# A change to a kernel

A Trainium2 kernel in Tile. Each change is traced through the code before it is run; then its result is given, and at the end why.

## The inputs

From the reference program:

~~~python
D_MODEL = 1024
BATCH = 1
SEQ = 2048
DEPTH = 2
HEAD_DIM = 64
N_Q_HEADS = 8
N_KV_HEADS = 2
Q_PER_KV = N_Q_HEADS // N_KV_HEADS
ATTN_WIDTH = N_Q_HEADS * HEAD_DIM
KV_WIDTH = N_KV_HEADS * HEAD_DIM
WINDOW = 128
ATTN_BLOCK = 128
ROPE_DIM = HEAD_DIM // 4
ROPE_THETA = 500000.0
N_SG_GROUPS = 8
SG_GROUP_DIM = 64
SG_WIDTH = N_SG_GROUPS * SG_GROUP_DIM
SG_CHUNK = 128
EVEN_GATE_WIDTH = ATTN_WIDTH + SG_WIDTH
EVEN_SPLITS = tuple(int(s) for s in np.cumsum([ATTN_WIDTH, KV_WIDTH, KV_WIDTH, SG_WIDTH, SG_WIDTH]))
EVEN_IN_WIDTH = EVEN_SPLITS[-1] + EVEN_GATE_WIDTH
RNN_WIDTH = D_MODEL
RNN_HEADS = 8
RNN_HEAD_DIM = RNN_WIDTH // RNN_HEADS
CONV_WIDTH = 4
CONV_PAD = (2, 1)
RG_LRU_C = 8.0
ODD_IN_WIDTH = 2 * RNN_WIDTH
N_EVEN = (DEPTH + 1) // 2
N_ODD = DEPTH // 2
DEEPNORM_ALPHA = (2 * DEPTH) ** 0.25
DEEPNORM_BETA = (8 * DEPTH) ** -0.25
LN_EPS = 1e-5
NEG_INF = -1e30
kernel_name = "hybrid_swa_gmlp_rglru_deepnorm_encoder"
_first_inputs = setup_inputs
~~~

The reference program's inputs, by name, type and shape:

~~~text
x: float32 [1, 2048, 1024]
c: float32 [1, 1024]
positions: int32 [1, 2048]
ada_w: float32 [2, 1024, 3072]
ada_b: float32 [2, 3072]
ln_g: float32 [2, 1024]
ln_b: float32 [2, 1024]
ev_w_in: float32 [1, 1024, 2816]
ev_w_out: float32 [1, 1024, 1024]
ev_sink: float32 [1, 8]
ev_sg_ln_g: float32 [1, 512]
ev_sg_ln_b: float32 [1, 512]
ev_sg_w: float32 [1, 8, 128, 128]
ev_sg_b: float32 [1, 8, 128]
od_w_in: float32 [1, 1024, 2048]
od_conv_w: float32 [1, 4, 1024]
od_conv_b: float32 [1, 1024]
od_w_a: float32 [1, 2, 8, 128, 128]
od_b_a: float32 [1, 2, 1024]
od_w_x: float32 [1, 2, 8, 128, 128]
od_b_x: float32 [1, 2, 1024]
od_lam: float32 [1, 2, 1024]
od_w_out: float32 [1, 1024, 1024]
~~~

## The kernel

This version passes the check below. Parts that the changes do not touch are left out, as marked.

~~~python
from contextlib import ExitStack
import concourse.bass as bass
import concourse.tile as tile
from concourse import mybir
from concourse._compat import with_exitstack
F32 = mybir.dt.float32
F32R = mybir.dt.float32r
I32 = mybir.dt.int32
AF = mybir.ActivationFunctionType
ALU = mybir.AluOpType
AX = mybir.AxisListType
PSUM = bass.MemoryType.PSUM
DRAM = bass.MemoryType.DRAM
S = 2048
D = 1024
KD = D // 128
C = 512
NT = S // C
ALPHA = 4.0 ** 0.25
EPS = 1e-5
BIG = 8e30
INV_FREQ = (1.0, 0.1939227432012558, 0.03760603070259094, 0.007292664609849453, 0.0014142135623842478,
            0.00027424818836152554, 5.3182957344688475e-05, 1.0313385246263351e-05)
PI = 3.14159265358979323846
PI_CLAMP = 3.1415925
BATCH = 2
NEL = 5
PE_FROM = 14
XH = 1
XB = 2
# ... lines 31 to 72 left out
):
    nc = tc.nc
    act = nc.scalar.activation
    tt = nc.vector.tensor_tensor
    ts = nc.vector.tensor_scalar
    stt = nc.vector.scalar_tensor_tensor
    load = nc.sync.dma_start
    store = nc.sync.dma_start
    xs = x[0]
    left = nc.default_side
    right = "right" if left == "left" else "left"
    def pool(stack, name, side=None, bufs=1, space=None):
        kw = {} if space is None else {"space": space}
        if side is not None:
            kw["side"] = side
        return stack.enter_context(tc.tile_pool(name=name, bufs=bufs, reuse_waits="tile", **kw))
    const = pool(ctx, "const")
    dram = ctx.enter_context(tc.tile_pool(name="scratch", bufs=1, space=DRAM))
    h_d = []
    o_d = []
    for t in range(NT):
        h_d.append([])
        for i in range(2):
            hd = dram.tile([128, KD, C], F32, name=f"h_d{t}_{i}")
            h_d[t].append(hd)
        od = dram.tile([128, 4, C], F32, name=f"o_d{t}")
        o_d.append(od)
    x1_d = dram.tile([S, D], F32, name="x1_d")
    y_d = dram.tile([128, KD, S], F32, name="y_d")
    b_d = dram.tile([128, KD, S], F32, name="b_d")
    wo_d = []
    for i in range(16):
        wd = dram.tile([128, 2, C], F32, name=f"wo_d{i}")
        wo_d.append(wd)
    w_d = []
    for i in range(40):
        wd = dram.tile([128, 2, C], F32, name=f"w_d{i}")
        w_d.append(wd)
    ident = const.tile([128, 128], F32, name="ident")
    ident_r = const.tile([128, 128], F32R, name="ident_r")
    ones = const.tile([128, 128], F32, name="ones")
    nhalf = const.tile([128, 8], F32, name="nhalf")
    cond = const.tile([128, KD], F32, name="cond")
    vcol0 = const.tile([128, 56], F32, name="vcol0")
    vcol1 = const.tile([128, 88], F32, name="vcol1")
    shift = const.tile([128, 2, KD], F32, name="shift")
    scale = const.tile([128, 2, KD], F32, name="scale")
    psp = const.tile([128, 16], F32, name="psp")
    nsp = const.tile([128, 16], F32, name="nsp")
    hbx = const.tile([128, 16], F32, name="hbx")
    carry_f = const.tile([128, KD], F32, name="carry_f")
    halo_x = const.tile([128, KD, 4], F32, name="halo_x")
    halo_g = const.tile([128, KD, 2], F32, name="halo_g")
    first_h = const.tile([128, NT, KD], F32, name="first_h")
    first_a = const.tile([128, NT, KD], F32, name="first_a")
    def rsqrt_eps(dst, src, mul):
        n = dst.shape[-1]
        nc.gpsimd.tensor_scalar(out=dst, in0=src, scalar1=mul, scalar2=EPS, op0=ALU.mult, op1=ALU.add)
        nc.gpsimd.tensor_tensor(out=dst, in0=dst, in1=nhalf[:, 0:n], op=ALU.pow)
    def split(hi, lo, src):
        act(out=hi, in_=src, func=AF.Copy)
        tt(out=lo, in0=src, in1=hi.bitcast(F32), op=ALU.subtract)
    def mm3(ps, ahi, alo, bhi, blo, first, last):
        nc.tensor.matmul(ps, lhsT=ahi, rhs=bhi, start=first, stop=False)
        nc.tensor.matmul(ps, lhsT=ahi, rhs=blo, start=False, stop=False)
        nc.tensor.matmul(ps, lhsT=alo, rhs=bhi, start=False, stop=last)
    def bank(p, tag, shape=(128, C)):
        t = p.tile(list(shape), F32, tag=tag, name=tag)
        return t
    def modulation(mp, pp, tag, layer, part, n, gate=None):
        c0 = part * D + n * C
        acc = mp.tile([128, C], F32, tag="macc", bufs=2, name="macc")
        m = mp.m
        for k2 in range(KD // m):
            aw = mp.tile([128, m, C], F32, tag=tag, name="aw")
            load(out=aw, in_=ada_w[layer, k2 * m * 128:(k2 + 1) * m * 128, c0:c0 + C].rearrange(
                "(j p) n -> p j n", p=128))
            for j in range(m):
                k = m * k2 + j
                if k == 0:
                    ts(out=acc, in0=aw[:, j], scalar1=cond[:, 0:1], scalar2=None, op0=ALU.mult)
                else:
                    stt(out=acc, in0=aw[:, j], scalar=cond[:, k:k + 1], in1=acc, op0=ALU.mult, op1=ALU.add)
        ps = bank(*pp)
        if part == 2:
            brow = mp.tile([1, C], F32, tag="brow", bufs=1, name="brow")
            load(out=brow, in_=ada_b[layer:layer + 1, c0:c0 + C])
            tt(out=acc[0:1, :], in0=acc[0:1, :], in1=brow, op=ALU.add)
            nc.tensor.matmul(ps, lhsT=ones, rhs=acc, start=True, stop=True)
            act(out=gate[:, n * C:n * C + C], in_=ps, func=AF.Copy)
            return
        if layer == 0:
            pr, ks = slice(0, 128), slice(4 * n, 4 * n + 4)
            parts = acc.rearrange("p (k m) -> p k m", k=4)
        else:
            pr, ks = slice(64 * n, 64 * n + 64), slice(0, 8)
            parts = mp.tile([128, 8, 64], F32, tag="parts", bufs=1, name="parts")
            for a in range(2):
                nc.vector.tensor_copy(parts[:, :, 32 * a:32 * a + 32],
                                      acc[:, 256 * a:256 * a + 256].rearrange("p (k q) -> p k q", k=8))
        w = ks.stop - ks.start
        for k in range(w):
            nc.tensor.matmul(ps[pr, k:k + 1], lhsT=parts[:, k], rhs=ones[:, 0:1], start=True, stop=True)
        dst = (shift, scale)[part][pr, layer, ks]
        v0 = layer * 24 + part * 8
        bias = vcol0[pr, v0 + ks.start:v0 + ks.stop]
        if part == 1:
            stt(out=dst, in0=ps[pr, 0:w], scalar=1.0, in1=bias, op0=ALU.add, op1=ALU.add)
        else:
            tt(out=dst, in0=ps[pr, 0:w], in1=bias, op=ALU.add)
# ... lines 183 to 194 left out
    posi = st.tile([16, 128], I32, name="posi")
    load(out=posi, in_=positions.rearrange("o (b p) -> (o b) p", p=128))
    crow = st.tile([8, 128], F32, name="crow")
    load(out=crow, in_=c.rearrange("o (k p) -> (o k) p", p=128))
    nc.gpsimd.memset(ones, 1.0)
    nc.gpsimd.affine_select(out=ident, in_=ones, pattern=[[-1, 128]], compare_op=ALU.is_equal, fill=0.0,
                            base=0, channel_multiplier=1)
    nc.gpsimd.memset(nhalf, -0.5)
    vrow0 = st.tile([56, 128], F32, name="vrow0")
# ... lines 204 to 210 left out
    nsink = ap.tile([128, 8], F32, name="nsink")
# ... lines 212 to 215 left out
    class Ring:
        def __init__(self, p, q, tag, bufs, m):
            self.p, self.q, self.t, self.b, self.m = p, q, tag, bufs, m
        def tile(self, shape, dt, tag=None, bufs=None, name=None):
            if tag == "aw":
                r = self.p.tile(shape, dt, tag=self.t, bufs=self.b, name=name)
            else:
                r = self.q.tile(shape, dt, tag=tag, bufs=1, name=name)
            return r
    cos_t = ap.tile([128, 16, 8], F32, name="cos_t")
    sin_t = ap.tile([128, 16, 8], F32, name="sin_t")
    mask = ap.tile([128, 384], F32, name="mask")
    posf = st.tile([16, 128], F32, name="posf")
    nc.vector.tensor_copy(posf, posi)
    ps = bank(px, "px")
    nc.tensor.transpose(ps[:, 0:16], posf, ident[0:16, 0:16])
    ang = st.tile([128, 16, 8], F32, name="ang")
    for i in range(8):
        ts(out=ang[:, :, i], in0=ps[:, 0:16], scalar1=INV_FREQ[i], scalar2=None, op0=ALU.mult)
    angl = st.tile([128, 16, 8], F32, name="angl")
    turn = st.tile([128, 16, 8], F32, name="turn")
    tmp = st.tile([128, 16, 8], F32, name="tmp")
    nc.gpsimd.memset(angl, 0.0)
    magic = 12582912.0
    for lev in (1 << 20, 1 << 10, 1):
        ts(out=turn, in0=ang, scalar1=1.0 / (2.0 * PI * lev), scalar2=magic, op0=ALU.mult, op1=ALU.add)
        ts(out=turn, in0=turn, scalar1=-magic, scalar2=None, op0=ALU.add)
        for i, piece in enumerate(two_pi_pieces(lev)):
            dst = ang if i < 2 else angl
            stt(out=dst, in0=turn, scalar=-piece, in1=dst, op0=ALU.mult, op1=ALU.add)
    tt(out=ang, in0=ang, in1=angl, op=ALU.add)
    ts(out=turn, in0=ang, scalar1=PI, scalar2=-2.0 * PI, op0=ALU.is_gt, op1=ALU.mult)
    ts(out=tmp, in0=ang, scalar1=-PI, scalar2=2.0 * PI, op0=ALU.is_lt, op1=ALU.mult)
    tt(out=ang, in0=ang, in1=turn, op=ALU.add)
    tt(out=ang, in0=ang, in1=tmp, op=ALU.add)
    ts(out=ang, in0=ang, scalar1=PI_CLAMP, scalar2=-PI_CLAMP, op0=ALU.min, op1=ALU.max)
    act(out=sin_t, in_=ang, func=AF.Sin)
    stt(out=turn, in0=ang, scalar=-1.0, in1=ang, op0=ALU.mult, op1=ALU.max)
    ts(out=turn, in0=turn, scalar1=-1.0, scalar2=PI / 2.0, op0=ALU.mult, op1=ALU.add)
    act(out=cos_t, in_=turn, func=AF.Sin)
# ... lines 256 to 266 left out
    def k_place(n, p):
        if n not in kTs:
            kTs[n] = ap.tile([128, 4, 768], F32R, tag="kT", bufs=2, name="kT")
        return kTs[n][:, :, p * 128:p * 128 + 128]
    vts = {}
    NB = S // 128
# ... lines 273 to 275 left out
    def build(u, part=range(4)):
        t, uu = divmod(u, 2)
        hT = hTs.setdefault(u, ([], []))
        for k2 in part:
            xp = jp.tile([128, 2, 256], F32, tag="xp", bufs=2, name="xp")
            load(out=xp, in_=xs[u * 256:u * 256 + 256, k2 * 256:k2 * 256 + 256].rearrange("(b p) f -> p b f", p=128))
            hi = jp.tile([128, 2, 256], F32R, tag="act", bufs=18, name="hhi")
            lo = jp.tile([128, 2, 256], F32R, tag="act", bufs=18, name="hlo")
# ... lines 284 to 287 left out
            h = jp.tile([128, 2, 256], F32, tag="hm", bufs=2, name="hm")
            for j in range(2):
                k = 2 * k2 + j
                act(out=h[:, j], in_=ps[:, j], func=AF.Identity, scale=scale[:, 0, k:k + 1],
                    bias=shift[:, 0, k:k + 1])
            split(hi, lo, h)
            for j in range(2):
                hT[0].append(hi[:, j])
                hT[1].append(lo[:, j])
            for d, r in zip(h_d[t], (hi, lo)):
                store(out=d[:, 2 * k2:2 * k2 + 2, uu * 256:uu * 256 + 256], in_=r.bitcast(F32))
    def project(blk):
# ... lines 300 to 310 left out
        qk = ap.tile([128, 10, 64], F32, tag="qk", bufs=4, name="qk")
        qkb[blk] = qk
        act(out=qk[:, 8:10, :], in_=pk[:, 0:128].rearrange("p (h d) -> p h d", h=2), func=AF.Copy)
        vt = ap.tile([128, 128], F32, tag="vt", bufs=7, name="vt")
# ... lines 315 to 317 left out
        rot = ap.tile([128, 4, 10, 8], F32, tag="rot", bufs=2, name="rot")
# ... lines 319 to 331 left out
        ks = ap.tile([128, 4, 128], F32R, tag="ks", bufs=2, name="ks")
# ... lines 333 to 335 left out
        tt(out=ks[:, 2:4, :].rearrange("p k (u d) -> p k u d", u=2),
           in0=kf[:, :, None, :].to_broadcast([128, 2, 2, 64]), in1=kd.bitcast(F32), op=ALU.subtract)
# ... lines 338 to 348 left out
    def window(blk):
        lo_b = max(blk - 1, 0)
        return lo_b, min(blk + 2, NB) - lo_b
    def scores(blk):
# ... lines 353 to 355 left out
        W = nb * 128
# ... lines 357 to 360 left out
        qs = ap.tile([128, 8, 128], F32R, tag="qs", bufs=1, name="qs")
        qt = ap.tile([128, 8, 128], F32R, tag="qT", bufs=2, name="qT")
        nm = ap.tile([128, 8], F32, tag="nm", bufs=2, name="nm")
        rs = ap.tile([128, 8], F32, tag="rs", bufs=2, name="rs")
        es = ap.tile([128, 8], F32, tag="es", bufs=2, name="es")
        P = ap.tile([128, 8, 384], F32, tag="P", bufs=3, name="P")
# ... lines 367 to 395 left out
        T = (tail[-1] if tail and blk % 2 else tq).tile([128, 12, 256], F32, tag="T", bufs=1, name="T")
# ... lines 397 to 420 left out
    def values(blk):
# ... lines 422 to 430 left out
        o = ap.tile([128, 4, 128], F32, tag="oq", bufs=1, name="oq")
# ... lines 432 to 437 left out
    def split_w(ks):
        for k in ks:
            raw = st.tile([128, 768], F32, tag="raw", bufs=2, name="raw")
            load(out=raw, in_=ev_w_in[0, k * 128:k * 128 + 128, 0:768])
            split(wqh[:, k], wql[:, k], raw)
    wqh = jp.tile([128, KD, 768], F32R, name="wqh")
    wql = jp.tile([128, KD, 768], F32R, name="wql")
# ... lines 445 to 467 left out
    def act_pair():
        hi = cp.tile([128, 2, C], F32R, tag="act", bufs=12, name="ahi")
        lo = cp.tile([128, 2, C], F32R, tag="act", bufs=12, name="alo")
        return hi, lo
    def load_hT(t):
        hT = ([], [])
        for k2 in range(4):
            hi, lo = act_pair()
            nc.sync.dma_start(out=hi.bitcast(F32), in_=h_d[t][0][:, 2 * k2:2 * k2 + 2, :])
            nc.sync.dma_start(out=lo.bitcast(F32), in_=h_d[t][1][:, 2 * k2:2 * k2 + 2, :])
            for j in range(2):
                hT[0].append(hi[:, j])
                hT[1].append(lo[:, j])
        return hT
    pja = pool(sp, "pja", right, bufs=2, space=PSUM)
    def early_unit(c0, k):
        raw = ap.tile([128, C], F32, tag="qk", bufs=4, name="raw0")
        load(out=raw, in_=ev_w_in[0, k * 128:k * 128 + 128, c0:c0 + C])
        hl = cp.tile([128, 2, C], F32R, tag="hl", bufs=8, name="hl")
        split(hl[:, 0], hl[:, 1], raw)
        return hl
# ... lines 489 to 502 left out
    def after(ins, preds):
        for p in preds:
            tc.add_manual_dep(ins.ins, p.ins.name,
                              mybir.DependencyInfo(mybir.DependencyClass.NoSync, mybir.DependencyReason.DATA),
                              reason="table order")
    def wunit(srcs, perm=False):
        raw = tp.tile([128, C], F32, tag="raw", bufs=3, name="raw")
        for dst, src in srcs(raw):
            r = load(out=dst, in_=src)
        hl = cp.tile([128, 2, C], F32R, tag="hl", bufs=8, name="hl")
# ... lines 513 to 523 left out
    def banks():
        if turn is None:
            return [bank(pj, "pj") for _ in range(4)]
        r = []
        for _ in range(4):
            r.append(bank(*((pja, "pja"), (px, "px"), (pjb, "pjb"))[turn[0] % 6 // 2]))
            turn[0] += 1
        return r
    def job_cm(unit, hT):
        ps = banks()
        for k in range(KD):
            hl = unit(k)
            for i in range(4):
                sl = slice(i * 128, i * 128 + 128)
                mm3(ps[i], hl[:, 0, sl], hl[:, 1, sl], hT[0][k], hT[1][k], k == 0, k == KD - 1)
        return ps
    def job_tm(unit, hT, order=range(KD)):
        ps = banks()
        for i, k in enumerate(order):
            hl = unit(k)
            for b in range(4):
                sl = slice(b * 128, b * 128 + 128)
                mm3(ps[b], hT[0][k][:, sl], hT[1][k][:, sl], hl[:, 0], hl[:, 1], i == 0, i == KD - 1)
        return ps
    def norm_rows(p, z, dst, g_bc, b_bc, parts=1):
        st6 = p.tile([128, 2, 6], F32, tag="st6", bufs=2, name="st6")
        for n in range(2):
            nc.vector.bn_stats(st6[:, n, :], z[:, n * C:n * C + C])
        mv = p.tile([128, 2], F32, tag="mv", bufs=2, name="mv")
        nc.vector.bn_aggr(mv, st6.rearrange("p a b -> p (a b)"))
        rstd = p.tile([128, 1], F32, tag="rstd", bufs=2, name="rstd")
# ... lines 555 to 564 left out
    g_bc = bp.tile([128, D], F32, name="g_bc")
    b_bc = bp.tile([128, D], F32, name="b_bc")
    gate0 = bp.tile([128, D], F32, name="gate0")
    gate1 = bp.tile([128, D], F32, name="gate1")
    gates = (gate0, gate1)
    load(out=g_bc, in_=ln_g[0:1, :].broadcast_to([128, D]))
    load(out=b_bc, in_=ln_b[0:1, :].broadcast_to([128, D]))
    wsT = bp.tile([128, 8, 128], F32, name="wsT")
    bias_sg = bp.tile([128, 4, 128], F32, name="bias_sg")
    for g in range(2):
        wr = bp.tile([128, 4, 128], F32, tag="wsr", bufs=1, name="wsr")
        load(out=wr, in_=ev_sg_w[0, 4 * g:4 * g + 4].rearrange("g p q -> p g q"))
# ... lines 577 to 582 left out
        load(out=bias_sg[64 * u:64 * u + 64], in_=bs[u].broadcast_to([64, 4, 128]))
# ... lines 584 to 587 left out
    for i in range(4):
        stt(out=bias_sg[:, i, :], in0=ps[:, i * 128:i * 128 + 128], scalar=vcol0[:, 52 + i:53 + i],
            in1=bias_sg[:, i, :], op0=ALU.mult, op1=ALU.add)
    def cols(w, c0):
        return lambda k: (lambda raw: [(raw, w[k * 128:k * 128 + 128, c0:c0 + C])])
    def out_rows(w, c0):
        def f(k):
            if k < 4:
                return lambda raw: [(raw[64 * u:64 * u + 64], w[256 * u + 64 * k:256 * u + 64 * k + 64, c0:c0 + C])
                                    for u in range(2)]
            return lambda raw: [(raw, w[k * 128:k * 128 + 128, c0:c0 + C])]
        return f
    w0 = ev_w_in[0]
    w1 = ev_w_out[0]
    def put_y(y, slot, yt, yp):
        split(yp[0][:, slot % 2], yp[1][:, slot % 2], yt)
        y[0][slot] = yp[0][:, slot % 2]
        y[1][slot] = yp[1][:, slot % 2]
    def sgate(t, hT):
# ... lines 607 to 613 left out
        for b in range(4):
            pv = ps[b].rearrange("p (g d) -> p g d", g=8)
            mu = bp.tile([128, 8], F32, tag="mu", bufs=2, name="mu")
# ... lines 617 to 619 left out
            v = bp.tile([128, 8, 64], F32, tag="sv", bufs=5, name="sv")
# ... lines 621 to 623 left out
            sq = bp.tile([128, 8, 64], F32, tag="sq", bufs=2, name="sq")
            act(out=sq, in_=v, func=AF.Square)
            var = bp.tile([128, 8], F32, tag="var", bufs=2, name="var")
            nc.vector.tensor_reduce(out=var, in_=sq, axis=AX.X, op=ALU.add)
            rsqrt_eps(var, var, 1.0 / 64.0)
            tt(out=v, in0=v, in1=var[:, :, None].to_broadcast([128, 8, 64]), op=ALU.mult)
        gu = bp.tile([128, 4, C], F32, tag="gu", bufs=1, name="gu")
# ... lines 631 to 643 left out
        for i in range(4):
# ... lines 645 to 649 left out
            yt = bp.tile([128, 4, 128], F32, tag="yt", bufs=2, name="yt")
            stt(out=yt, in0=ps.rearrange("p (b n) -> p b n", b=4), scalar=vcol0[:, 48 + i:49 + i],
                in1=bias_sg[:, i:i + 1, :].to_broadcast([128, 4, 128]), op0=ALU.mult, op1=ALU.add)
            yt = yt.rearrange("p b n -> p (b n)")
            tt(out=yt, in0=yt, in1=gu[:, i], op=ALU.mult)
            if i % 2 == 0:
                yp = act_pair()
            put_y(y, 4 + i, yt, yp)
        ca = cols(w0, 1792)
        ps = job_cm(lambda k: wunit(ca(k), perm=True), hT)
        for i in range(4):
            o = bp.tile([128, C], F32, tag="o", bufs=2, name="o")
            load(out=o, in_=o_d[t][:, i, :])
            yt = bp.tile([128, C], F32, tag="yt", bufs=2, name="yt2")
            with tc.high_priority():
                act(out=yt, in_=ps[i], func=AF.Silu)
            tt(out=yt, in0=yt, in1=o, op=ALU.mult)
            if i % 2 == 0:
                yp = act_pair()
            put_y(y, i, yt, yp)
        return y
    def project_out(t, y):
        zt = []
        for b in range(4):
            z = bp.tile([128, D], F32, tag="z", bufs=5, name="z")
            load(out=z, in_=xs[t * C + b * 128:t * C + b * 128 + 128, :])
            zt.append(z)
        for n in range(2):
            cw = out_rows(w1, n * C)
            ps = job_tm(lambda k: wunit(cw(k)), y, (4, 5, 6, 7, 0, 1, 2, 3))
            for b in range(4):
                gz = bp.tile([128, C], F32, tag="gz", bufs=2, name="gz")
                with tc.high_priority():
                    tt(out=gz, in0=ps[b], in1=gate0[:, n * C:n * C + C], op=ALU.mult)
                zs = zt[b][:, n * C:n * C + C]
                stt(out=zs, in0=zs, scalar=ALPHA, in1=gz, op0=ALU.mult, op1=ALU.add)
        for b in range(4):
            r = t * C + b * 128
            norm_rows(bp, zt[b], x1_d[r:r + 128, :], g_bc, b_bc)
    def build1(t):
        hT = ([], [])
        for k2 in range(4):
            hi, lo = act_pair()
            if k2 % XH == 0:
                xp = tp.tile([128, 16, 64 * XH], F32, tag="xp", bufs=XB, name="xp")
                for a in range(4):
                    f0 = 256 * a + 64 * k2
                    load(out=xp[32 * a:32 * a + 32],
                         in_=x1_d[t * C:t * C + C, f0:f0 + 64 * XH].rearrange("(c i) f -> i c f", i=32))
            for j in range(2):
                k = 2 * k2 + j
                f0 = 32 * (k % (2 * XH))
                h = tp.tile([128, C], F32, tag="hm", bufs=2, name="hm")
                nc.vector.transpose(out=h.rearrange("p (c i) -> p c i", i=32), in_=xp[:, :, f0:f0 + 32])
                act(out=hi[:, j], in_=h, func=AF.Identity, scale=scale[:, 1, k:k + 1], bias=shift[:, 1, k:k + 1])
                ts(out=h, in0=h, scalar1=scale[:, 1, k:k + 1], scalar2=shift[:, 1, k:k + 1], op0=ALU.mult, op1=ALU.add)
                nc.gpsimd.tensor_tensor(out=lo[:, j], in0=h, in1=hi[:, j].bitcast(F32), op=ALU.subtract)
                hT[0].append(hi[:, j])
                hT[1].append(lo[:, j])
        return hT
    def prepare(i, pred):
        raw = bp.tile([128, C], F32, tag="praw", bufs=2, name="praw")
        hl = bp.tile([128, 2, C], F32R, tag="phl", bufs=2, name="phl")
        if i < 16:
            n, k = divmod(i, KD)
            after(load(out=raw, in_=od_w_out[0, k * 128:k * 128 + 128, n * C:n * C + C]), [pred])
            tt(out=raw, in0=raw, in1=gate1[:, n * C:n * C + C], op=ALU.mult)
            dst = wo_d[i]
        elif i < 48:
            n, k = divmod(i - 16, KD)
            rows = od_w_in[0].rearrange("(a k q) n -> k a q n", a=4, q=32)
            for a in range(4):
                after(load(out=raw[32 * a:32 * a + 32], in_=rows[k, a, :, n * C:n * C + C]), [pred])
            dst = w_d[i - 16]
        else:
            g = i - 48
            v = raw.rearrange("p (e m n) -> p e m n", e=2, m=2)
            after(load(out=v[:, :, 0, :], in_=od_w_a[0, :, g].rearrange("e i j -> i e j")), [pred])
            after(load(out=v[:, :, 1, :], in_=od_w_x[0, :, g].rearrange("e i j -> i e j")), [pred])
            dst = w_d[i - 16]
        split(hl[:, 0], hl[:, 1], raw)
        store(out=dst, in_=hl.bitcast(F32))
    def vectors1():
        vrow1 = bp.tile([88, 128], F32, name="vrow1")
        load(out=vrow1[0:32], in_=od_conv_w.rearrange("o j (k p) -> (o j k) p", p=128))
        load(out=vrow1[32:40], in_=od_conv_b.rearrange("o (k p) -> (o k) p", p=128))
        load(out=vrow1[40:56], in_=od_b_a.rearrange("o e (k p) -> (o e k) p", p=128))
        load(out=vrow1[56:72], in_=od_b_x.rearrange("o e (k p) -> (o e k) p", p=128))
        load(out=vrow1[72:88], in_=od_lam.rearrange("o e (k p) -> (o e k) p", p=128))
        ps = bank(pm, "pm")
        nc.tensor.transpose(ps[:, 0:88], vrow1, ident[0:88, 0:88])
        act(out=vcol1, in_=ps[:, 0:88], func=AF.Copy)
        lam = vcol1[:, 72:88]
        la = bp.tile([128, 16], F32, name="la")
        lb = bp.tile([128, 16], F32, name="lb")
        ly = bp.tile([128, 16], F32, name="ly")
        l2 = bp.tile([128, 16], F32, name="l2")
        ts(out=la, in0=lam, scalar1=-1.0, scalar2=None, op0=ALU.mult)
        tt(out=lb, in0=la, in1=lam, op=ALU.min)
        nc.gpsimd.memset(ly, 2.718281828459045)
        nc.gpsimd.tensor_tensor(out=lb, in0=ly, in1=lb, op=ALU.pow)
        ts(out=ly, in0=lb, scalar1=2.0, scalar2=None, op0=ALU.add)
        nc.vector.reciprocal(ly, ly)
        tt(out=ly, in0=ly, in1=lb, op=ALU.mult)
        tt(out=l2, in0=ly, in1=ly, op=ALU.mult)
# ... lines 755 to 758 left out
        tt(out=lb, in0=lb, in1=ly, op=ALU.mult)
        ts(out=lb, in0=lb, scalar1=2.0, scalar2=None, op0=ALU.mult)
        stt(out=lb, in0=la, scalar=0.0, in1=lb, op0=ALU.max, op1=ALU.add)
        ts(out=psp, in0=lb, scalar1=4.0, scalar2=None, op0=ALU.mult)
        ts(out=nsp, in0=lb, scalar1=-8.0, scalar2=None, op0=ALU.mult)
# ... lines 764 to 766 left out
    for t, (i0, i1) in enumerate(((0, 8), (8, 24), (24, 38), (38, 56))):
        for i in range(i0, i1):
            todo.append((48 * t + 48 * (i - i0 + 1) // (i1 - i0), order[i]))
    for t in range(NT):
        y = sgate(t, hT)
        for m in mods.get(t, []):
            modulation(Ring(bp, bp, "aw", 2, 2), (pm, "pm"), "aw", *m, gate=gates[m[0]])
        hT = load_hT(t + 1) if t + 1 < NT else build1(0)
        project_out(t, y)
        if t == 0:
            vectors1()
    sd.close()
    sp.close()
    turn = None
    pj = pool(sa, "pj1", bufs=5, space=PSUM)
    pm = pool(sa, "pm1", bufs=3, space=PSUM)
    se = ExitStack()
    rp = pool(se, "rnn", right)
    sf = ExitStack()
    fp = pool(sf, "front", left)
    tp = fp
    zero = fp.tile([128, 516], F32, name="zero")
    nc.gpsimd.memset(zero, 0.0)
    nc.gpsimd.memset(halo_x, 0.0)
    nc.gpsimd.memset(halo_g, 0.0)
    WM = 514
    def el(tag, bufs, dt=F32, w=WM):
        t = (rp if tag in ("G", "sg") else fp).tile([128, w], dt, tag=tag, bufs=bufs, name=tag)
        return t
    def el2(tag, bufs):
        t = rp.tile([128, 2, WM], F32, tag=tag, bufs=bufs, name=tag)
        return t
    def unit1(i):
        hl = cp.tile([128, 2, C], F32R, tag="hl", bufs=8, name="hl")
        nc.sync.dma_start(out=hl.bitcast(F32), in_=w_d[i])
        return hl
    def job1(hT, c0):
        return job_cm(lambda k: unit1(c0 // C * KD + k), hT)
    def span(t):
        j0 = 2 if t == 0 else 0
        return j0, (514 if t == NT - 1 else 512) - j0
    def x_job(t, hT, s):
        X = []
        for i, p in enumerate(job1(hT, s * C)):
# ... lines 811 to 814 left out
            nc.gpsimd.tensor_copy(xt[:, 0:4], halo_x[:, g, :])
            if t == NT - 1:
                nc.gpsimd.memset(xt[:, 516:518], 0.0)
            else:
# ... lines 819 to 822 left out
    def g_job(t, hT, s):
        G = []
        for i, p in enumerate(job1(hT, D + s * C)):
            g = 4 * s + i
            gt = el("G", 5)
            src = gt[:, 2:514]
            if t == NT - 1:
                src = p
            else:
                with tc.high_priority():
                    act(out=src, in_=p, func=AF.Copy)
            sg = el("sg", 2, w=C)
            r = act(out=sg, in_=src, func=AF.Tanh, scale=0.5)
            if t < NT - 1:
                after(r, state["last"])
                state["pend"].append(r)
            stt(out=gt[:, 2:514], in0=sg, scalar=1.0, in1=src, op0=ALU.add, op1=ALU.mult)
            nc.gpsimd.tensor_copy(gt[:, 0:2], halo_g[:, g, :])
            if t < NT - 1:
                nc.gpsimd.tensor_copy(halo_g[:, g, :], gt[:, 512:514])
            G.append(gt)
        return G
    def front(t, s, X):
        j0, W = span(t)
        w = slice(j0, j0 + W)
        pieces = [(j0, W)] if W <= C else [(0, 256), (256, W - 256)]
        res = []
        for g0 in range(0, 4, BATCH):
            sig, tab, root = [], state["pend"], []
            state["pend"] = []
            ra, T, ii = {}, {}, {}
            for i in range(g0, g0 + BATCH):
                g = 4 * s + i
# ... lines 856 to 859 left out
                for j in range(1, 4):
                    stt(out=xc[:, w], in0=xt[:, j0 + j:j0 + j + W], scalar=vcol1[:, 8 * j + g:8 * j + g + 1],
                        in1=xc[:, w], op0=ALU.mult, op1=ALU.add)
                xhi = el("xhi", 2, F32R)
                xlo = el("xlo", 2, F32R)
                split(xhi[:, w], xlo[:, w], xc[:, w])
                hl = rp.tile([128, 2, C], F32R, tag="hg", bufs=2, name="hg")
                nc.sync.dma_start(out=hl.bitcast(F32), in_=w_d[32 + g])
                ra[i] = el2("ra", NEL)
                T[i] = el2("T", NEL)
                ii[i] = el2("ii", NEL)
                for e in range(2):
                    q = 8 * e + g
                    for m in range(2):
                        for p0, n in pieces:
                            p = bank(pm, "pm")
                            sl = slice((2 * e + m) * 128, (2 * e + m) * 128 + 128)
                            mm3(p[:, 0:n], hl[:, 0, sl], hl[:, 1, sl], xhi[:, p0:p0 + n], xlo[:, p0:p0 + n], True,
                                True)
                            if m == 0:
                                r = act(out=ra[i][:, e, p0:p0 + n], in_=p[:, 0:n], func=AF.Sigmoid,
                                        bias=vcol1[:, 40 + q:41 + q])
                                after(r, state["last"])
                                sig.append(r)
                            else:
                                r = act(out=ii[i][:, e, p0:p0 + n], in_=p[:, 0:n], func=AF.Tanh, scale=0.5,
                                        bias=hbx[:, q:q + 1])
                                after(r, state["last"])
                                tab.append(r)
                    r = act(out=T[i][:, e, w], in_=ra[i][:, e, w], func=AF.Tanh, scale=psp[:, q:q + 1])
                    tab.append(r)
                stt(out=ii[i][:, :, w], in0=ii[i][:, :, w], scalar=1.0,
                    in1=xc[:, None, w].to_broadcast([128, 2, W]), op0=ALU.add, op1=ALU.mult)
            for i in range(g0, g0 + BATCH):
                for e in range(2):
                    q = 8 * e + 4 * s + i
                    r = act(out=ra[i][:, e, w], in_=ra[i][:, e, w], func=AF.Exp, scale=nsp[:, q:q + 1])
                    after(r, sig)
                    tab.append(r)
            for i in range(g0, g0 + BATCH):
                g = 4 * s + i
                tw, bw = T[i][:, :, w], ii[i][:, :, w]
                r = act(out=tw, in_=tw, func=AF.Sqrt, scale=0.25)
                after(r, tab)
                root.append(r)
                stt(out=tw, in0=ra[i][:, :, w], scalar=1.0, in1=tw, op0=ALU.add, op1=ALU.mult)
                tt(out=bw, in0=bw, in1=tw, op=ALU.mult)
                for e in range(2):
                    t_, a_, b_ = T[i][:, e, w], ra[i][:, e, w], ii[i][:, e, w]
                    if e == 0:
                        nc.vector.tensor_tensor_scan(out=t_, data0=a_, data1=b_,
                                                     initial=0.0 if t == 0 else carry_f[:, g:g + 1], op0=ALU.mult,
                                                     op1=ALU.add)
                        if t < NT - 1:
                            nc.gpsimd.tensor_copy(carry_f[:, g:g + 1], T[i][:, 0, j0 + W - 1:j0 + W])
                    else:
                        nc.vector.tensor_tensor_scan(out=t_[:, ::-1], data0=a_[:, ::-1], data1=b_[:, ::-1],
                                                     initial=0.0, op0=ALU.mult, op1=ALU.add)
                        eng = nc.gpsimd if t < NT - 1 else nc.vector
                        eng.tensor_copy(first_h[:, t, g:g + 1], T[i][:, 1, j0:j0 + 1])
                        if t < NT - 1:
                            nc.vector.tensor_tensor_scan(out=b_[:, ::-1], data0=a_[:, ::-1],
                                                         data1=zero[:, w][:, ::-1], initial=1.0, op0=ALU.mult,
                                                         op1=ALU.add)
                            nc.gpsimd.tensor_copy(first_a[:, t, g:g + 1], ii[i][:, 1, j0:j0 + 1])
                nc.gpsimd.tensor_tensor(out=T[i][:, 0, w], in0=T[i][:, 0, w], in1=T[i][:, 1, w], op=ALU.add)
                res.append((T[i][:, 0], ii[i][:, 1]))
            state["last"] = root
        return res
    y3 = ([], [])
    def back(t, s, res, G):
        j0, W = span(t)
        w = slice(j0, j0 + W)
        tok = slice(t * C - 2 + j0, t * C - 2 + j0 + W)
        for i in range(4):
            g = 4 * s + i
            y, A = res[i]
            stt(out=y[:, w], in0=y[:, w], scalar=0.5, in1=G[i][:, w], op0=ALU.mult, op1=ALU.mult)
            if t == NT - 1:
                store(out=y_d[:, g, t * C - 2:t * C], in_=y[:, 0:2])
                if i % 2 == 0:
                    yp = act_pair()
                split(yp[0][:, i % 2], yp[1][:, i % 2], y[:, 2:514])
                y3[0].append(yp[0][:, i % 2])
                y3[1].append(yp[1][:, i % 2])
            else:
                store(out=y_d[:, g, tok], in_=y[:, w])
                stt(out=A[:, w], in0=A[:, w], scalar=0.5, in1=G[i][:, w], op0=ALU.mult, op1=ALU.mult)
                store(out=b_d[:, g, tok], in_=A[:, w])
    for t in range(NT):
        if t < NT - 1:
            for s in range(2):
                X = x_job(t, hT, s)
                if s == 1:
                    nxt = build1(t + 1)
                f = front(t, s, X)
                back(t, s, f, g_job(t, hT, s))
            hT = nxt
        else:
            X0 = x_job(t, hT, 0)
            f0 = front(t, 0, X0)
            X1 = x_job(t, hT, 1)
            f1 = front(t, 1, X1)
            sf.close()
            back(t, 0, f0, g_job(t, hT, 0))
            G1 = g_job(t, hT, 1)
    def unit_out(i):
        hl = cp.tile([128, 2, C], F32R, tag="hl", bufs=8, name="hl")
        nc.sync.dma_start(out=hl.bitcast(F32), in_=wo_d[i])
        return hl
    def part_out(ps, hl, k):
        for b in range(4):
            sl = slice(b * 128, b * 128 + 128)
            mm3(ps[b], y3[0][k][:, sl], y3[1][k][:, sl], hl[:, 0], hl[:, 1], k == 0, k == KD - 1)
    ps3 = [banks(), [bank(pj, "pj")] + [bank(pm, "pm") for _ in range(3)]]
    for n in range(2):
        for k in range(4):
            part_out(ps3[n], unit_out(n * KD + k), k)
    wo = [[None] * KD, [None] * KD]
    def resident(p, n, k):
        w = p.tile([128, 2, C], F32R, name=f"wo{n}_{k}")
        nc.sync.dma_start(out=w.bitcast(F32), in_=wo_d[n * KD + k])
        wo[n][k] = w
    oq = pool(ctx, "outq", left)
    cr = oq.tile([128, NT, KD], F32, name="cr")
    for t in range(NT - 2, -1, -1):
        if t == NT - 2:
            nc.vector.tensor_copy(cr[:, t], first_h[:, t + 1])
        else:
            tt(out=cr[:, t], in0=first_a[:, t + 1], in1=cr[:, t + 1], op=ALU.mult)
            tt(out=cr[:, t], in0=cr[:, t], in1=first_h[:, t + 1], op=ALU.add)
    def load_y(t):
        if t == NT - 1:
            return y3
        y = ([], [])
        for k2 in range(4):
            yt = oq.tile([128, 2, C], F32, tag="yt", bufs=2, name="yt")
            load(out=yt, in_=y_d[:, 2 * k2:2 * k2 + 2, t * C:t * C + C])
            bt = oq.tile([128, 2, C], F32, tag="bt", bufs=2, name="bt")
            n = C if t < NT - 2 else C - 2
            load(out=bt[:, :, 0:n], in_=b_d[:, 2 * k2:2 * k2 + 2, t * C:t * C + n])
            for j in range(2):
                k = 2 * k2 + j
                for u, c0, c1 in ((t, 0, C - 2), (t + 1, C - 2, C)):
                    if u < NT - 1:
                        stt(out=yt[:, j, c0:c1], in0=bt[:, j, c0:c1], scalar=cr[:, u, k:k + 1],
                            in1=yt[:, j, c0:c1], op0=ALU.mult, op1=ALU.add)
            hi, lo = act_pair()
            split(hi, lo, yt)
            for j in range(2):
                y[0].append(hi[:, j])
                y[1].append(lo[:, j])
        return y
    def residual_tile(t, b):
        r = t * C + b * 128
        z = oq.tile([128, D], F32, tag="z", bufs=4, name="z")
        load(out=z, in_=x1_d[r:r + 128, :])
        return z
    zt = [residual_tile(NT - 1, b) for b in range(4)]
    for k in range(1):
        resident(oq, 0, k)
    back(NT - 1, 1, f1, G1)
    y2 = load_y(NT - 2)
    for n in range(2):
        for k in range(4, KD):
            part_out(ps3[n], unit_out(n * KD + k), k)
    se.close()
    op = pool(ctx, "outp", right)
    g_bc = op.tile([128, D], F32, name="g_bc1")
    b_bc = op.tile([128, D], F32, name="b_bc1")
    load(out=g_bc, in_=ln_g[1:2, :].broadcast_to([128, D]))
    load(out=b_bc, in_=ln_b[1:2, :].broadcast_to([128, D]))
    def finish(t, b, z):
        r = t * C + b * 128
        norm_rows(op, z, out[0, r:r + 128, :], g_bc, b_bc, 2 if t == 0 and b == 3 else 1)
    for n in range(2):
        cs = slice(n * C, n * C + C)
        for b in range(4):
            stt(out=zt[b][:, cs], in0=zt[b][:, cs], scalar=ALPHA, in1=ps3[n][b], op0=ALU.mult, op1=ALU.add)
    for b in range(4):
        finish(NT - 1, b, zt[b])
    for n in range(2):
        for k in range(KD):
            if wo[n][k] is None:
                resident(op, n, k)
    cnt = 0
    zt = [residual_tile(NT - 2, b) for b in range(4)]
    for n in range(2):
        cs = slice(n * C, n * C + C)
        ps = banks() if n == 0 else [bank(pj, "pj")] + [bank(pm, "pm") for _ in range(3)]
        for k in range(KD):
            for b in range(4):
                sl = slice(b * 128, b * 128 + 128)
                mm3(ps[b], y2[0][k][:, sl], y2[1][k][:, sl], wo[n][k][:, 0], wo[n][k][:, 1], k == 0, k == KD - 1)
        for b in range(4):
            stt(out=zt[b][:, cs], in0=zt[b][:, cs], scalar=ALPHA, in1=ps[b], op0=ALU.mult, op1=ALU.add)
            if n == 1:
                finish(NT - 2, b, zt[b])
    for t in range(NT - 3, -1, -1):
        y = load_y(t)
        for b0, n in ((0, 0), (0, 1), (2, 0), (2, 1)):
            for b in (b0, b0 + 1):
                if n == 0:
                    zt[b] = residual_tile(t, b)
                z = zt[b]
                sl = slice(b * 128, b * 128 + 128)
                ps = bank(pj, "pj") if cnt % 8 < 5 else bank(pm, "pm")
                cnt += 1
                cs = slice(n * C, n * C + C)
                for k in range(KD):
                    mm3(ps, y[0][k][:, sl], y[1][k][:, sl], wo[n][k][:, 0], wo[n][k][:, 1], k == 0, k == KD - 1)
                stt(out=z[:, cs], in0=z[:, cs], scalar=ALPHA, in1=ps, op0=ALU.mult, op1=ALU.add)
                if n == 1:
                    finish(t, b, z)
_INS = ["x", "c", "positions", "ada_w", "ada_b", "ln_g", "ln_b", "ev_w_in", "ev_w_out", "ev_sink", "ev_sg_ln_g",
        "ev_sg_ln_b", "ev_sg_w", "ev_sg_b", "od_w_in", "od_conv_w", "od_conv_b", "od_w_a", "od_b_a", "od_w_x",
        "od_b_x", "od_lam", "od_w_out"]
_OUTS = [((1, 2048, 1024), "float32")]
def kernel(**inputs):
# ... lines 1079 to 1085 left out
    for name in _INS:
        a = _np.ascontiguousarray(inputs[name])
        arrays[f"in_{name}_dram"] = a
        args.append(nc.dram_tensor(f"in_{name}_dram", a.shape, _mybir.dt.from_np(a.dtype), kind="ExternalInput").ap())
    for i, (shape, dtype) in enumerate(_OUTS):
        dt = _mybir.dt.from_np(_np.dtype(dtype))
        args.append(nc.dram_tensor(f"out_{i}_dram", shape, dt, kind="ExternalOutput").ap())
# ... lines 1093 to 1098 left out
~~~

## The check

Each version is built for the chip and then run in the instruction-level simulator with its race detector on. The run must end, and the outputs must be finite and agree with the reference within bounds. A version can fail by a data race, a semaphore race, a deadlock, NaN or inf, wrong values, a read of memory that it has not written, or a refusal by the build. The simulator fills memory that was never written with NaN and refuses most reads of bytes that still belong to an earlier tile. Tile gives a tile its slot at its first write; tiles of one tag take their slots in the order in which the code first writes them, while other ready work may be reordered; a deadlock over slots is found when the kernel is built.

## Change 1, to the kernel above

~~~diff
--- before.py
+++ after.py
@@ -98,8 +98,11 @@
         od = dram.tile([128, 4, C], F32, name=f"o_d{t}")
         o_d.append(od)
     x1_d = dram.tile([S, D], F32, name="x1_d")
-    y_d = dram.tile([128, KD, S], F32, name="y_d")
+    y_d = dram.tile([128, KD, 2], F32, name="y_d")
+    a_d = dram.tile([128, KD, S], F32, name="a_d")
     b_d = dram.tile([128, KD, S], F32, name="b_d")
+    f_d = dram.tile([128, KD, S], F32, name="f_d")
+    g_d = dram.tile([128, KD, S], F32, name="g_d")
     wo_d = []
     for i in range(16):
         wd = dram.tile([128, 2, C], F32, name=f"wo_d{i}")
@@ -123,8 +126,7 @@
     carry_f = const.tile([128, KD], F32, name="carry_f")
     halo_x = const.tile([128, KD, 4], F32, name="halo_x")
     halo_g = const.tile([128, KD, 2], F32, name="halo_g")
-    first_h = const.tile([128, NT, KD], F32, name="first_h")
-    first_a = const.tile([128, NT, KD], F32, name="first_a")
+    carry_b = const.tile([128, NT, KD], F32, name="carry_b")
     def rsqrt_eps(dst, src, mul):
         n = dst.shape[-1]
         nc.gpsimd.tensor_scalar(out=dst, in0=src, scalar1=mul, scalar2=EPS, op0=ALU.mult, op1=ALU.add)
@@ -785,8 +787,6 @@
     sf = ExitStack()
     fp = pool(sf, "front", left)
     tp = fp
-    zero = fp.tile([128, 516], F32, name="zero")
-    nc.gpsimd.memset(zero, 0.0)
     nc.gpsimd.memset(halo_x, 0.0)
     nc.gpsimd.memset(halo_g, 0.0)
     WM = 514
@@ -904,26 +904,23 @@
                 root.append(r)
                 stt(out=tw, in0=ra[i][:, :, w], scalar=1.0, in1=tw, op0=ALU.add, op1=ALU.mult)
                 tt(out=bw, in0=bw, in1=tw, op=ALU.mult)
-                for e in range(2):
-                    t_, a_, b_ = T[i][:, e, w], ra[i][:, e, w], ii[i][:, e, w]
-                    if e == 0:
-                        nc.vector.tensor_tensor_scan(out=t_, data0=a_, data1=b_,
-                                                     initial=0.0 if t == 0 else carry_f[:, g:g + 1], op0=ALU.mult,
-                                                     op1=ALU.add)
-                        if t < NT - 1:
-                            nc.gpsimd.tensor_copy(carry_f[:, g:g + 1], T[i][:, 0, j0 + W - 1:j0 + W])
-                    else:
-                        nc.vector.tensor_tensor_scan(out=t_[:, ::-1], data0=a_[:, ::-1], data1=b_[:, ::-1],
-                                                     initial=0.0, op0=ALU.mult, op1=ALU.add)
-                        eng = nc.gpsimd if t < NT - 1 else nc.vector
-                        eng.tensor_copy(first_h[:, t, g:g + 1], T[i][:, 1, j0:j0 + 1])
-                        if t < NT - 1:
-                            nc.vector.tensor_tensor_scan(out=b_[:, ::-1], data0=a_[:, ::-1],
-                                                         data1=zero[:, w][:, ::-1], initial=1.0, op0=ALU.mult,
-                                                         op1=ALU.add)
-                            nc.gpsimd.tensor_copy(first_a[:, t, g:g + 1], ii[i][:, 1, j0:j0 + 1])
+                t_, a_, b_ = T[i][:, 0, w], ra[i][:, 0, w], ii[i][:, 0, w]
+                nc.vector.tensor_tensor_scan(out=t_, data0=a_, data1=b_,
+                                             initial=0.0 if t == 0 else carry_f[:, g:g + 1], op0=ALU.mult,
+                                             op1=ALU.add)
+                if t < NT - 1:
+                    nc.gpsimd.tensor_copy(carry_f[:, g:g + 1], T[i][:, 0, j0 + W - 1:j0 + W])
+                    tok = slice(t * C - 2 + j0, t * C - 2 + j0 + W)
+                    store(out=a_d[:, g, tok], in_=ra[i][:, 1, w])
+                    store(out=b_d[:, g, tok], in_=ii[i][:, 1, w])
+                    store(out=f_d[:, g, tok], in_=t_)
+                    continue
+                t_, a_, b_ = T[i][:, 1, w], ra[i][:, 1, w], ii[i][:, 1, w]
+                nc.vector.tensor_tensor_scan(out=t_[:, ::-1], data0=a_[:, ::-1], data1=b_[:, ::-1],
+                                             initial=0.0, op0=ALU.mult, op1=ALU.add)
+                nc.vector.tensor_copy(carry_b[:, t, g:g + 1], T[i][:, 1, j0:j0 + 1])
                 nc.gpsimd.tensor_tensor(out=T[i][:, 0, w], in0=T[i][:, 0, w], in1=T[i][:, 1, w], op=ALU.add)
-                res.append((T[i][:, 0], ii[i][:, 1]))
+                res.append(T[i][:, 0])
             state["last"] = root
         return res
     y3 = ([], [])
@@ -933,19 +930,17 @@
         tok = slice(t * C - 2 + j0, t * C - 2 + j0 + W)
         for i in range(4):
             g = 4 * s + i
-            y, A = res[i]
+            if t < NT - 1:
+                store(out=g_d[:, g, tok], in_=G[i][:, w])
+                continue
+            y = res[i]
             stt(out=y[:, w], in0=y[:, w], scalar=0.5, in1=G[i][:, w], op0=ALU.mult, op1=ALU.mult)
-            if t == NT - 1:
-                store(out=y_d[:, g, t * C - 2:t * C], in_=y[:, 0:2])
-                if i % 2 == 0:
-                    yp = act_pair()
-                split(yp[0][:, i % 2], yp[1][:, i % 2], y[:, 2:514])
-                y3[0].append(yp[0][:, i % 2])
-                y3[1].append(yp[1][:, i % 2])
-            else:
-                store(out=y_d[:, g, tok], in_=y[:, w])
-                stt(out=A[:, w], in0=A[:, w], scalar=0.5, in1=G[i][:, w], op0=ALU.mult, op1=ALU.mult)
-                store(out=b_d[:, g, tok], in_=A[:, w])
+            store(out=y_d[:, g, :], in_=y[:, 0:2])
+            if i % 2 == 0:
+                yp = act_pair()
+            split(yp[0][:, i % 2], yp[1][:, i % 2], y[:, 2:514])
+            y3[0].append(yp[0][:, i % 2])
+            y3[1].append(yp[1][:, i % 2])
     for t in range(NT):
         if t < NT - 1:
             for s in range(2):
@@ -981,34 +976,30 @@
         nc.sync.dma_start(out=w.bitcast(F32), in_=wo_d[n * KD + k])
         wo[n][k] = w
     oq = pool(ctx, "outq", left)
-    cr = oq.tile([128, NT, KD], F32, name="cr")
-    for t in range(NT - 2, -1, -1):
-        if t == NT - 2:
-            nc.vector.tensor_copy(cr[:, t], first_h[:, t + 1])
-        else:
-            tt(out=cr[:, t], in0=first_a[:, t + 1], in1=cr[:, t + 1], op=ALU.mult)
-            tt(out=cr[:, t], in0=cr[:, t], in1=first_h[:, t + 1], op=ALU.add)
     def load_y(t):
-        if t == NT - 1:
-            return y3
         y = ([], [])
-        for k2 in range(4):
-            yt = oq.tile([128, 2, C], F32, tag="yt", bufs=2, name="yt")
-            load(out=yt, in_=y_d[:, 2 * k2:2 * k2 + 2, t * C:t * C + C])
-            bt = oq.tile([128, 2, C], F32, tag="bt", bufs=2, name="bt")
-            n = C if t < NT - 2 else C - 2
-            load(out=bt[:, :, 0:n], in_=b_d[:, 2 * k2:2 * k2 + 2, t * C:t * C + n])
-            for j in range(2):
-                k = 2 * k2 + j
-                for u, c0, c1 in ((t, 0, C - 2), (t + 1, C - 2, C)):
-                    if u < NT - 1:
-                        stt(out=yt[:, j, c0:c1], in0=bt[:, j, c0:c1], scalar=cr[:, u, k:k + 1],
-                            in1=yt[:, j, c0:c1], op0=ALU.mult, op1=ALU.add)
-            hi, lo = act_pair()
-            split(hi, lo, yt)
-            for j in range(2):
-                y[0].append(hi[:, j])
-                y[1].append(lo[:, j])
+        n = C if t < NT - 2 else C - 2
+        for k in range(KD):
+            parts = []
+            for tag, src, bufs in (("at", a_d, 3), ("bt", b_d, 3), ("ft", f_d, 2), ("gt", g_d, 2)):
+                p = oq.tile([128, C], F32, tag=tag, bufs=bufs, name=tag)
+                load(out=p[:, 0:n], in_=src[:, k, t * C:t * C + n])
+                parts.append(p)
+            at, bt, ft, gt = parts
+            h = bt[:, 0:n]
+            nc.vector.tensor_tensor_scan(out=h[:, ::-1], data0=at[:, 0:n][:, ::-1], data1=h[:, ::-1],
+                                         initial=carry_b[:, t + 1, k:k + 1], op0=ALU.mult, op1=ALU.add)
+            if t > 0:
+                nc.gpsimd.tensor_copy(carry_b[:, t, k:k + 1], bt[:, 0:1])
+            nc.gpsimd.tensor_tensor(out=ft[:, 0:n], in0=ft[:, 0:n], in1=h, op=ALU.add)
+            stt(out=ft[:, 0:n], in0=ft[:, 0:n], scalar=0.5, in1=gt[:, 0:n], op0=ALU.mult, op1=ALU.mult)
+            if n < C:
+                load(out=ft[:, n:C], in_=y_d[:, k, :])
+            if k % 2 == 0:
+                hi, lo = act_pair()
+            split(hi[:, k % 2], lo[:, k % 2], ft)
+            y[0].append(hi[:, k % 2])
+            y[1].append(lo[:, k % 2])
         return y
     def residual_tile(t, b):
         r = t * C + b * 128
~~~

### Trace

1. The hunks, in order.
- DRAM: `y_d` shrinks to `[128, KD, 2]`; `a_d`, `f_d`, `g_d` of `[128, KD, S]` are new.
- const: `first_h` and `first_a` go; `carry_b` `[128, NT, KD]` comes.
- front pool: `zero` and its memset go.
- `front`: only the forward scan runs for t < 3, followed by stores of `ra`, `ii`, `T`, then `continue`. For t = 3 the backward scan, `carry_b` and the sum remain.
- `back`: t < 3 stores `G`; t = 3 stores two columns into `y_d`, then splits.
- `load_y`: `cr` goes; tags `at`, `bt` (3 bufs), `ft`, `gt` (2 bufs), a reverse scan per k, a sum, a gate, a split.

2. Token geometry. `span` gives t=0: j0=2, W=510; t=1 and t=2: j0=0, W=512; t=3: j0=0, W=514. With `tok = t*C - 2 + j0`, the stored ranges are 0..510, 510..1022 and 1022..1534, in each of `a_d`, `b_d`, `f_d`, `g_d`. Column j of each tile is token tC-2+j, so `G[i][:, w]` matches the other three. For `G`, columns 0:2 come from `halo_g`, columns 2:514 from the stt; at t=0, w starts at 2. All stored columns are written.

3. Does `load_y` read an unwritten DRAM byte? t=2: n=510, tokens 1024..1534, covered by blocks 1 and 2. t=1: 512..1024, covered by blocks 1 and 2. t=0: 0..512, covered by blocks 0 and 1. Every k from 0 to 7 is stored, since g = 4s+i with s in 0,1 and BATCH groups 0..2, 2..4. The scratch tensors are pool tiles, so the tracking orders load after store. No gap remains.

4. Columns 510:512 of `ft` at t=2 are tokens 1534 and 1535. `store(out=y_d[:, g, :], in_=y[:, 0:2])` at t=3 writes t*C-2 = 1534 and 1535, after the multiplication by 0.5 and G. The stt covers only 0:n and `load(out=ft[:, n:C], in_=y_d[:, k, :])` writes the columns past it, so those two values are not gated twice. The split then reads all 512 columns. `back(NT - 1, 1, f1, G1)` precedes `load_y(NT - 2)`, so k=4..7 are also written.

5. What do the stores hold? `ra[i]` is the Exp result, `a`; the stt into `tw` only reads it. `ii[i]` is `bw` after its multiplication by `tw`. Formerly the cumulative product overwrote `b_`; that scan is removed, so `ii[:, 1]` stays b. `t_` is `T[i][:, 0, w]` after the forward scan, and nothing adds to it because `continue` precedes the sum. Values match their names.

6. Boundary state. At t=3 the scan from 0.0 covers tokens 2047 down to 1534, and `carry_b[:, 3, g]` takes column j0=0, token 1534. `load_y(2)` starts at token 1533 with that value as initial. After the scan `bt[:, 0:1]` is token 1024, copied to `carry_b[:, 2, k]`. `load_y(1)` starts at 1023 with it, and writes `carry_b[:, 1, k]` for token 512. `load_y(0)` starts at 511 and skips the copy. Recurrence h[j] = a[j]h[j+1] + b[j] is the same as before, exact instead of corrected with a product. Calls run t=2, 1, 0, so no slice is read before its write.

7. In-place scan: out and `data1` are both `h[:, ::-1]`, same start, step and count. Can a later element be overwritten before it is read? The output position equals the input position already consumed, in the same descending order. The Trainium skill's hazard for overlapping operands concerns 2-port modes with a shifted source; this scan has two tensor sources and no shift. All operands are SBUF fp32, and tiles start at partition 0.

8. Legality elsewhere. The gpsimd add and copy touch SBUF only. The copy into `carry_b` reads the same partitions the vector scan wrote, and Tile orders the two engines. DMA slices are `[128, n]` against `[128, n]`; the tail is `[128, 2]` on both sides. `split` writes F32R slices as before.

9. `continue` effects. `res` is empty for t < 3; would `back` index it? Its t < 3 branch stores G and continues before `res[i]`. `state["last"] = root` stands outside the i loop and still runs. At t=3 `res` receives four bare tiles and `y = res[i]` matches. The branch `return y3` is gone, but calls are for 2, 1, 0 only.

10. `act` slots: 12. `y3` holds 8 tiles; its first four (two pairs) are last used by `part_out` for k 0..3 of both n, written before `load_y(2)`. Then 4 live tiles plus 8 for `y2` make 12. The new loop takes a pair at even k, first written by that k's split: four pairs, same order as before. `ft`, `gt`, `at`, `bt` release within their own k; nothing later holds them. There is no cycle.

11. Space while `rp` and `oq` are both live, with padding to 32 bytes. `rp`: ra, T, ii 15 × 4128 = 61920; G 5 × 2080 = 10400; sg 4096; hg 8192; sum 84608. `cp`: act 49152 + hl 32768 = 81920. const, new: 2848. `oq`: z 16384, wo 4096, at 6144, bt 6144, ft 4096, gt 4096 = 40960. Total 210336 bytes. Usable is 224 KiB - 16 KiB = 212992, so 2656 bytes remain on the printed tiles. The old total was 206496, so growth is 3840. The opening of `cp` is left out; an unprinted tile there could matter. The printed lines fit.

12. After `se.close()`, `op` needs 2 × 4096 plus 15 × 4096 = 69632 plus the partly hidden `norm_rows` tiles, against 84608 freed; about 17 KiB stand open. PSUM is untouched.

13. Removed names: `zero`, `first_h`, `first_a`, `cr` have no remaining printed use. Parts of `x_job` and `front` are left out, and no printed line suggests a use there.

14. DMA sources being recycled: `ra`, `ii`, `T` have 5 slots and `G` 5; the stores are readers of these tiles, so the next first write waits for their completion. The forward `carry_f` copy also only reads.

15. Weighing: no fault was found. The riskiest access is the tail of block 2, `load(out=ft[:, n:C], in_=y_d[:, k, :])`, closed by the t=3 store of `y[:, 0:2]`; the thin space margin of step 11 is the remaining doubt. A pass is expected.

Verdict before the run: it passes the check (chance of passing: 85 in 100).

### Result

The version passed the check. It also gave the right result on a Trainium2 chip.

## Why change 1 passed

A near version was refused by the build:

~~~text
ValueError: Not enough space for pool "outq" with 52 kb per partition, max_allocated=0 in MemoryType.SB. There was 42.4375 kb per partition left
  Pool allocated at kernel.py:88
  line 1088, in kernel: kernel_body(tc, *args)
~~~

From that version to this one:

~~~diff
--- before.py
+++ after.py
@@ -980,28 +980,25 @@
         y = ([], [])
         n = C if t < NT - 2 else C - 2
-        for k2 in range(4):
-            ks = slice(2 * k2, 2 * k2 + 2)
+        for k in range(KD):
             parts = []
-            for tag, src in (("at", a_d), ("bt", b_d), ("ft", f_d), ("gt", g_d)):
-                p = oq.tile([128, 2, C], F32, tag=tag, bufs=2, name=tag)
-                load(out=p[:, :, 0:n], in_=src[:, ks, t * C:t * C + n])
+            for tag, src, bufs in (("at", a_d, 3), ("bt", b_d, 3), ("ft", f_d, 2), ("gt", g_d, 2)):
+                p = oq.tile([128, C], F32, tag=tag, bufs=bufs, name=tag)
+                load(out=p[:, 0:n], in_=src[:, k, t * C:t * C + n])
                 parts.append(p)
             at, bt, ft, gt = parts
-            for j in range(2):
-                k = 2 * k2 + j
-                h = bt[:, j, 0:n]
-                nc.vector.tensor_tensor_scan(out=h[:, ::-1], data0=at[:, j, 0:n][:, ::-1], data1=h[:, ::-1],
-                                             initial=carry_b[:, t + 1, k:k + 1], op0=ALU.mult, op1=ALU.add)
-                if t > 0:
-                    nc.gpsimd.tensor_copy(carry_b[:, t, k:k + 1], bt[:, j, 0:1])
-            nc.gpsimd.tensor_tensor(out=ft[:, :, 0:n], in0=ft[:, :, 0:n], in1=bt[:, :, 0:n], op=ALU.add)
-            stt(out=ft[:, :, 0:n], in0=ft[:, :, 0:n], scalar=0.5, in1=gt[:, :, 0:n], op0=ALU.mult, op1=ALU.mult)
+            h = bt[:, 0:n]
+            nc.vector.tensor_tensor_scan(out=h[:, ::-1], data0=at[:, 0:n][:, ::-1], data1=h[:, ::-1],
+                                         initial=carry_b[:, t + 1, k:k + 1], op0=ALU.mult, op1=ALU.add)
+            if t > 0:
+                nc.gpsimd.tensor_copy(carry_b[:, t, k:k + 1], bt[:, 0:1])
+            nc.gpsimd.tensor_tensor(out=ft[:, 0:n], in0=ft[:, 0:n], in1=h, op=ALU.add)
+            stt(out=ft[:, 0:n], in0=ft[:, 0:n], scalar=0.5, in1=gt[:, 0:n], op0=ALU.mult, op1=ALU.mult)
             if n < C:
-                load(out=ft[:, :, n:C], in_=y_d[:, ks, :])
-            hi, lo = act_pair()
-            split(hi, lo, ft)
-            for j in range(2):
-                y[0].append(hi[:, j])
-                y[1].append(lo[:, j])
+                load(out=ft[:, n:C], in_=y_d[:, k, :])
+            if k % 2 == 0:
+                hi, lo = act_pair()
+            split(hi[:, k % 2], lo[:, k % 2], ft)
+            y[0].append(hi[:, k % 2])
+            y[1].append(lo[:, k % 2])
         return y
     def residual_tile(t, b):
~~~

The easiest place to break was SBUF space: `oq = pool(ctx, "outq", left)` opens while `rp` and `cp` still hold their tiles, and the new `load_y` needs four streams where the old one had two.

In the near version each of `at`, `bt`, `ft`, `gt` was `[128, 2, C]` with `bufs=2`. That is 4 × 2 × 4096 = 32768 bytes. With `z` at 16384 and `wo` at 4096, the pool needs 53248 bytes, the message's 52 kb. It had 42.4375 kb, or 43456 bytes, so it was 9792 short.

The accepted version walks one k at a time through `p = oq.tile([128, C], F32, tag=tag, bufs=bufs, name=tag)`. The four tags take 6144 + 6144 + 4096 + 4096 = 20480 bytes and the pool 40960, which fits with 2496 to spare. The rule, that a pool's tags times their bufs must fit the space left per partition, comes from the message.

The values hold as well. Blocks 0 to 2 store tokens 0 to 1533 in `a_d`, `b_d`, `f_d` and `g_d`. Tokens 1534 and 1535 come finished from `y_d`, loaded outside the range 0:n of the gating `stt`. `carry_b` is written for block t + 1 before block t's reverse scan reads it. One `act_pair` per even k keeps the old demand on `act`.

The trace in hindsight. Step 11 decided it: its sum leaves 2656 bytes after `outq`. The near version's message implies 43456 - 40960 = 2496. The 160 bytes between them belong to something the printed lines do not show, and they do not change the outcome. Its old total, 206496, and the growth of 3840 recount correctly. One detail of step 3 is false: it says that blocks 1 and 2 cover tokens 1024 to 1533, but block 1 ends at token 1021, so block 2 covers them alone. Its conclusion that no byte is unwritten still holds.

Steps 2 to 6 close coverage, the double gating and the carries, and step 10 closes the `act` slots. Steps 11, 12 and 13 rested partly on left-out lines: an unprinted tile, the `norm_rows` tiles, and possible uses of removed names in `x_job` and `front`. The simulator pass settles these for the build. The separate chip result settles the values there.

To carry over. When a change adds streamed tiles to a pool opened beside large live pools, sum every tag's padded bytes times its bufs against the space left at that moment, before checking the values.
